# A change to a kernel

A Trainium2 kernel in raw Bass. Each change is traced through the code before it is run; then its result is given, and at the end why.

## The inputs

From the reference program:

~~~python
D_MODEL = 1024
BATCH = 1
SEQ = 1024
DEPTH = 1
DEC_BATCH = 1
DEC_SEQ = 64
PAST_LEN = 2048
CHUNK = 64
HEAD_DIM = 64
N_HEADS_A = 8
N_IDX_HEADS = 8
IDX_DIM = 64
TOPK_MAX = 256
N_HEADS_B = 8
N_KV_B = 2
GROUP_B = N_HEADS_B // N_KV_B
WINDOW = 128
WINDOW_CHUNKS = WINDOW // CHUNK
NUM_BUCKETS = 32
MAX_DISTANCE = 1024
D_FF = 4 * D_MODEL
EPS = 1e-6
Q_BLOCK = 128
NEG_INF = -1e30
WIDTH_A = N_HEADS_A * HEAD_DIM
WIDTH_B = N_HEADS_B * HEAD_DIM
SPLITS = (WIDTH_A, HEAD_DIM, HEAD_DIM, N_IDX_HEADS * IDX_DIM, IDX_DIM, N_IDX_HEADS,
          WIDTH_B, N_KV_B * HEAD_DIM, N_KV_B * HEAD_DIM, D_MODEL, D_MODEL)
IN_COLS = sum(SPLITS)
kernel_name = 'hybrid_stream_dsa_swa_step'
_drawn_inputs = setup_inputs
def setup_inputs(seed: int = 0) -> dict:
    key = jax.random.key(seed)
    ks = jax.random.split(key, 24)
    f32 = jnp.float32
    def nrm(k, shape, s):
        return jax.random.normal(k, shape, f32) * s
    w_c = min(WINDOW, PAST_LEN)
    return {
        'x_prompt': nrm(ks[0], (BATCH, SEQ, D_MODEL), 1.0),
        'x_sample': nrm(ks[1], (DEC_BATCH, DEC_SEQ, D_MODEL), 1.0),
        'cache_k_a': nrm(ks[2], (DEPTH, DEC_BATCH, PAST_LEN, HEAD_DIM), 1.0),
        'cache_v_a': nrm(ks[3], (DEPTH, DEC_BATCH, PAST_LEN, HEAD_DIM), 1.0),
        'cache_kidx': nrm(ks[4], (DEPTH, DEC_BATCH, PAST_LEN, IDX_DIM), 1.0),
        'cache_k_win': nrm(ks[5], (DEPTH, DEC_BATCH, w_c, N_KV_B, HEAD_DIM), 1.0),
        'cache_v_win': nrm(ks[6], (DEPTH, DEC_BATCH, w_c, N_KV_B, HEAD_DIM), 1.0),
        'c_prompt': nrm(ks[7], (BATCH, D_MODEL), 1.0),
        'c_sample': nrm(ks[8], (DEC_BATCH, D_MODEL), 1.0),
        'w_ada': nrm(ks[9], (DEPTH, D_MODEL, 6 * D_MODEL), 0.5 * D_MODEL ** -0.5),
        'b_ada': nrm(ks[10], (DEPTH, 6 * D_MODEL), 0.02),
        'g_norm1': 1.0 + nrm(ks[11], (DEPTH, D_MODEL), 0.05),
        'w_in': nrm(ks[12], (DEPTH, D_MODEL, IN_COLS), D_MODEL ** -0.5),
        'w_oa': nrm(ks[13], (DEPTH, WIDTH_A, D_MODEL), WIDTH_A ** -0.5),
        'w_ob': nrm(ks[14], (DEPTH, WIDTH_B, D_MODEL), WIDTH_B ** -0.5),
        'w_out': nrm(ks[15], (DEPTH, D_MODEL, D_MODEL), D_MODEL ** -0.5),
        'sinks': nrm(ks[16], (DEPTH, N_HEADS_B), 1.0),
        'rel_table': nrm(ks[17], (NUM_BUCKETS, N_HEADS_A + N_HEADS_B), 0.5),
        'g_norm2': 1.0 + nrm(ks[18], (DEPTH, D_MODEL), 0.05),
        'w_up': nrm(ks[19], (DEPTH, D_MODEL, D_FF), D_MODEL ** -0.5),
        'w_down': nrm(ks[20], (DEPTH, D_FF, D_MODEL), D_FF ** -0.5),
        'g_final': 1.0 + nrm(ks[21], (D_MODEL,), 0.05),
    }
def setup_inputs(seed=0):
    import zlib
    import numpy as np
    out = dict(_drawn_inputs(seed))
    spreads = {}
    factors = {'cache_k_a': 3.769,
     'cache_v_a': 3.176,
     'cache_kidx': 3.468,
     'sinks': 22.651,
     'rel_table': 4.677}
    for name, (base, spread) in spreads.items():
        noise = np.random.default_rng([zlib.crc32(name.encode()), seed]).standard_normal(out[name].shape)
        drawn = base * np.exp(spread * noise) if base else spread * noise
        out[name] = jnp.asarray(drawn.astype(out[name].dtype))
    for name, factor in factors.items():
        out[name] = (out[name] * factor).astype(out[name].dtype)
    return out
~~~

## The kernel

This version passes the check below. Parts that the changes do not touch are left out, as marked.

~~~python
from contextlib import ExitStack, contextmanager
import concourse.bass as bass
from concourse import mybir
F32 = mybir.dt.float32
F32R = mybir.dt.float32r
I32 = mybir.dt.int32
ALU = mybir.AluOpType
ACT = mybir.ActivationFunctionType
AX = mybir.AxisListType.X
P = 128
DM = 1024
SEQ = 1024
DEC = 64
PAST = 2048
CHUNK = 64
HD = 64
TOPK = 256
NBUCKETS = 32
# ... lines 19 to 24 left out
TOK = SEQ + DEC
KT = DM // P
NT = 9
NBLK = SEQ // P
SKEYS = PAST + DEC
GROUPS = [(0, 364), (364, 362), (726, 362)]
ACTW = KT * TOK
REL0 = SKEYS
RELS = SKEYS + P
NBANK = 6
# ... lines 35 to 63 left out
class Count:
    def __init__(self, n=0):
        self.n = n
    def next(self, k=1):
        self.n = self.n + k
        return self.n
# ... lines 70 to 112 left out
def hybrid_step(nc, x_prompt, x_sample, cache_k_a, cache_v_a, cache_kidx, cache_k_win, cache_v_win,
# ... lines 114 to 117 left out
    with ExitStack() as ctx:
# ... lines 119 to 126 left out
        A, B, C = 0, 2 * ACTW, 4 * ACTW
        W = 5 * ACTW
        S = W + 6 * 1024
        w_raw = [at(f"w_raw{s}", [P, 1024], F32, W + 1024 * s) for s in range(2)]
        w_hi = [at(f"w_hi{s}", [P, 1024], F32R, W + 2048 + 1024 * s) for s in range(2)]
        w_lo = [at(f"w_lo{s}", [P, 1024], F32R, W + 4096 + 1024 * s) for s in range(2)]
# ... lines 133 to 140 left out
        ident = keep("ident", [P, P])
        swap_at = small[0]
        swap = keep("swap", [P, P])
        swap_r = keep("swap_r", [P, P], F32R)
        diag_r = keep("diag_r", [P, P], F32R)
        z_out_at = small[0]
        z_out = keep("z_out", [P, 2, TOK])
# ... lines 148 to 154 left out
        row_sq = keep("row_sq", [P, NT])
# ... lines 156 to 182 left out
        x_sq = at("x_sq", [P, DM], F32, B + 13312)
        vec_rows = at("vec_rows", [80, P], F32, B + 14336)
        table_sb = at("table_sb", [NBUCKETS, 16], F32, B + 14464)
        onehot = at("onehot", [NBUCKETS, RELS], F32, B + 14480)
# ... lines 187 to 193 stand in the diff
        kI_lo = at("kI_lo", [P, TOK], F32R, B + 1088)
        kIS_hi = at("kIS_hi", [P, PAST], F32R, B + 2176)
        kIS_lo = at("kIS_lo", [P, PAST], F32R, B + 4224)
        kidx_tok = at("kidx_tok", [P, NT, HD], F32, B + 8512)
        qI_hl = [at(f"qI_hl{s}", [P, 2 * QTOK], F32R, B + 9088 + 2 * QTOK * s) for s in range(2)]
        cacheI = at("cacheI", [P, 16, 2, HD], F32, B + 12416)
        relu_d = [at(f"relu_d{s}", [P, 1024], F32, B + 14464 + 1024 * s) for s in range(2)]
        score = at("score", [P, SEL_W], F32, C)
        selmask = at("selmask", [P, SEL_W], F32R, C)
# ... lines 203 to 266 left out
        psum = ctx.enter_context(nc.psum_tensor("psum", [P, 8, 512], F32))
        psum_w = psum[:, :, :].rearrange("p b c -> p (b c)")
        def bank(b, n=512, rows=slice(0, P)):
            return psum_w[rows, 512 * b:512 * b + n]
        zT = nc.dram_tensor("zT_scratch", (NTILE * P, TOK), F32, kind="Internal")
        xTd = nc.dram_tensor("xT_scratch", (DM, TOK), F32, kind="Internal")
        relF = nc.dram_tensor("rel_bias_scratch", (16, RELS), F32, kind="Internal")
        names = {}
        def sem(name):
            if name not in names:
                names[name] = ctx.enter_context(nc.semaphore(name))
            return names[name]
# ... lines 279 to 315 left out
        for pr in range(4):
            pieces += [(n, 2 * pr, SEL_OFF[b], 0, P * (b + 1)) for n, b in enumerate(SEL_BLOCKS)]
            pieces += [(NSEL - 1, pr, SEL_SAMPLE, c0, min(1024, SKEYS - c0)) for c0 in range(0, SKEYS, 1024)]
            pieces += [(n, 2 * pr + 1, SEL_OFF[b], 0, P * (b + 1)) for n, b in enumerate(SEL_BLOCKS)]
        NPIECE = len(pieces)
        PER_PAIR = NPIECE // 4
        LAST_SAMPLE = max(n for n, p in enumerate(pieces) if p[0] == NSEL - 1)
        last_of = [max(n for n, p in enumerate(pieces) if p[0] == g) for g in range(NSEL)]
# ... lines 324 to 330 stand in the diff
            for g in range(3):
                m = min(m for m in range(PER_PAIR) if steps_done(pr, m) >= KT * (g + 1))
                beside_at.setdefault(PER_PAIR * pr + m + 1, []).append((pr, g))
        def q_groups(n):
            grp = pieces[n][0]
            last = TOK if grp == NSEL - 1 else P * (SEL_BLOCKS[grp] + 1)
            return 3 * (n // PER_PAIR) + next(g + 1 for g, (c0, w) in enumerate(GROUPS) if last <= c0 + w)
# ... lines 338 to 345 stand in the diff
            return bank(6 + (NA + j) % 2, 512, slice(0, 2))[:, 2 * P:3 * P]
        def q_spans(g, odd):
            c0, n = GROUPS[g]
# ... lines 349 to 353 left out
        def sel_cols(n):
            if n < NSEL - 1:
                return slice(SEL_OFF[SEL_BLOCKS[n]], SEL_OFF[SEL_BLOCKS[n]] + P * (SEL_BLOCKS[n] + 1)), slice(0, P)
            return slice(SEL_SAMPLE, SEL_SAMPLE + SKEYS), slice(0, DEC)
        @block.sync
        def _(sp):
            jobs = Count()
            raw_in = sem("raw_in0"), sem("raw_in1")
            def twice(dst, make_src, signal):
# ... lines 363 to 395 stand in the diff
                    sp.dma_start(dst, src).then_inc(raw_in[slot], 16)
            def tiles(slot, k=KT):
                return w_raw[slot][:, :].rearrange("p (k n) -> p k n", k=k)
            def cols(w, width, col, k=KT):
                return bass.AP(w.tensor, col, [[width, P], [P * width, k], [1, 1024 // k]])
# ... lines 401 to 404 left out
                with loop(sp, trips, {jobs: 2}) as i:
                    for u in range(2):
                        load_in(t0, u, i)
# ... lines 408 to 420 stand in the diff
                sp.dma_start(cacheI[:, :, half, :], cache_kidx[0, 0].rearrange("(t p) d -> p t d", p=P))\
                    .then_inc(sem("cacheI_in"), 16)
            load_tile(IDX_TILES[1], 1)
# ... lines 424 to 437 left out
            def load_q(hh):
# ... lines 439 to 441 left out
                twice(lambda r: q_raw[r, :], lambda half: bass.AP(zT, row * TOK, [[TOK, HD], [1, TOK]]), sem("q_in"))
# ... lines 443 to 460 left out
            for slot in range(2):
                sp.wait_ge(sem(f"z_stored{slot}"), 16 * 7)
            twice(lambda r: kA_raw[r, :], lambda half: bass.AP(zT, T_KV * P * TOK, [[TOK, HD], [1, TOK]]), sem("kA_in"))
# ... lines 464 to 473 left out
            for slot in range(2):
                sp.wait_ge(sem(f"z_stored{slot}"), 16 * 15)
# ... lines 476 to 478 left out
            for dst_p, dst_s, tok, c0 in ((k_a_p, k_a_s, kv_tok, 0), (v_a_p, v_a_s, kv_tok, HD)):
                sp.dma_start(rows(dst_p), tok[:, 0:NBLK, c0:c0 + HD]).then_inc(stored, 16)
                sp.dma_start(dst_s[0, 0], tok[0:DEC, NBLK, c0:c0 + HD]).then_inc(stored, 16)
# ... lines 482 to 503 left out
            for half in range(2):
                r = slice(64 * half, 64 * half + 64)
                sp.dma_start(biasBS[r, :, :], bass.AP(relF, (8 + half) * RELS + REL0 - P - (DEC - 1),
                                                      [[1, DEC], [2 * RELS, 4], [1, 3 * CHUNK]])).then_inc(sem("biasBS_in"), 16)
            def load_ada_chunk(j):
                if j >= 2:
                    sp.wait_ge(sem("ada_used"), 4 + j - 1)
# ... lines 511 to 548 left out
            sp.dma_start(xT[:, :, :], bass.AP(xTd, 0, [[TOK, P], [P * TOK, KT], [1, TOK]])).then_inc(sem("xT_in"), 16)
# ... lines 550 to 558 left out
            sp.dma_start(g_fin[:, :], bass.AP(g_final.tensor, 0, [[0, P], [1, DM]])).then_inc(sem("gfin_in"), 16)
            for t in range(NT):
# ... lines 561 to 565 left out
            sp.wait_ge(sem("out_stored"), 16 * 12)
        @block.gpsimd
        def _(pl):
            jobs = Count()
# ... lines 570 to 579 stand in the diff
                pl.tensor_tensor(w_lo[slot][:, :], w_raw[slot][:, :], w_hi[slot][:, :].bitcast(F32),
                                 ALU.subtract).then_inc(sem("w_split"), 1)
            def splits(trips, body, dmas=1):
                per = {jobs: body, hi_made: body, raw_in[0]: 8 * body * dmas, raw_in[1]: 8 * body * dmas}
                with loop(pl, trips, per):
# ... lines 585 to 596 stand in the diff
            splits(8, 2)
            pl.wait_ge(sem("w_split"), 2 + jobs.n)
            for hh in range(16):
                q = q_hl[q_slot(hh)]
                pl.wait_ge(sem("q_hi"), hh + 1)
                pl.tensor_tensor(q[64:P, :], q_raw[64:P, ::-1], q[64:P, :].bitcast(F32), ALU.subtract)\
                    .then_inc(sem("q_split"), 1)
                pl.wait_ge(sem("q_split"), hh + 1)
                if hh % 2 == 1:
                    pair = hh // 2
                    if pair >= 2:
                        pl.wait_ge(sem("piece_made"), through(starts[pair - 1]))
                    for half in range(2):
                        pl.tensor_copy(q_pair[pair_slot(pair)][:, 64 * half:64 * half + 64],
                                       q_hl[q_slot(hh - 1 + half)][:, 0:DEC].bitcast(F32)).then_inc(sem("q_pair_done"), 1)
                    pl.wait_ge(sem("q_pair_done"), hh + 1)
# ... lines 613 to 616 left out
        def _(pe):
            uses = Count()
            jobs = Count()
            def group_product(slot, kt, wk, wc, a_hi, a_lo, ak, c0, n, b, first=False, ready=None):
                whi = w_hi[slot][:, :].rearrange("p (k n) -> p k n", k=kt)
                wlo = w_lo[slot][:, :].rearrange("p (k n) -> p k n", k=kt)
                pe.wait_ge(sem("bank_free"), uses.next())
                for m, (k, a) in enumerate(zip(wk, ak)):
# ... lines 625 to 629 left out
                    if first and m == 0:
                        pe.wait_ge(sem("acc_full"), uses.n)
                        pe.sem_inc(sem("w_used"), 1)
                ins.then_inc(sem("acc_full"), 1)
            def start_job():
                pe.wait_ge(sem("w_split"), 2 + jobs.next())
            per = {jobs: 2, uses: 6}
            def project(trips):
                with loop(pe, trips, dict(per)) as i:
                    for u in range(2):
                        start_job()
                        for g, (c0, n) in enumerate(GROUPS):
# ... lines 642 to 656 stand in the diff
                pe.wait_ge(sem("ada_out"), n)
                for k in range(KT):
# ... lines 659 to 676 stand in the diff
                for m in range(n):
                    ins = pe.transpose(bank(6, 2 * m + 2)[:, 2 * m:2 * m + 2], mod_rows[:, (c0 + m) * P:(c0 + m + 1) * P],
# ... lines 679 to 697 stand in the diff
                                       cacheI[:, 8 * m + k, :, :].rearrange("p a d -> p (a d)"), ident[:, :])
                ins.then_inc(sem("cacheI_turned"), 1)
            def project_tile(u, between=None):
                start_job()
                for g, (c0, n) in enumerate(GROUPS):
                    pe.wait_ge(sem("h_lo_done"), -(-(c0 + n) // P))
# ... lines 704 to 716 stand in the diff
                                   ident[0:HD + 8, 0:HD + 8])
            ins.then_inc(sem("kidx_turned"), 1)
            def beside_step(pr, step):
                g, k = divmod(step, KT)
                c0, m = GROUPS[g]
                slot = pr % 2
                if k == 0 and g == 0:
                    start_job()
                if k == 0:
                    uses.next()
                    pe.wait_ge(sem("bank_free"), uses.n - (1 if pr == 0 and g == 0 else 3) + NBANK)
                    if pr == 3:
                        pe.wait_ge(sem("qI_lo"), 10 + g)
                for p, (w, x) in enumerate(((w_hi, h_hi), (w_hi, h_lo), (w_lo, h_hi))):
                    ins = pe.matmul(bank(4 + g, m), w[slot][:, k * P:k * P + P], x[:, k, c0:c0 + m],
                                    start=(k == 0 and p == 0), stop=(k == KT - 1 and p == 2))
                if k == 0 and g == 0:
                    pe.wait_ge(sem("acc_full"), uses.n)
                    pe.sem_inc(sem("w_used"), 1)
# ... lines 736 to 741 stand in the diff
            for n, (grp, h, _, c0, w) in enumerate(pieces):
                pr, m = divmod(n, PER_PAIR)
                pe.wait_ge(sem("qI_lo"), q_groups(n))
                if n >= 2:
                    pe.wait_ge(sem("relu_done"), n - 1)
                if grp < NSEL - 1:
                    q0 = P * SEL_BLOCKS[grp] - Q0
                    queries = qI_hl[pr % 2][:, (SEQ - Q0) * (h % 2) + q0:(SEQ - Q0) * (h % 2) + q0 + P]
                else:
                    queries = qI_hl[pr % 2][:, 2 * (SEQ - Q0):2 * QTOK]
# ... lines 752 to 766 left out
            pe.wait_ge(sem("bank_free"), uses.n + NBANK)
# ... lines 768 to 797 left out
            pe.wait_ge(sem("bank_free"), uses.n + NBANK)
# ... lines 799 to 878 left out
            def ada_chunk(j):
# ... lines 880 to 883 left out
                ins.then_inc(sem("ada_used"), 1)
# ... lines 885 to 966 left out
            def feed_forward(first):
                for d in range(4):
                    start_job()
                    for g, (c0, n) in enumerate(UP_GROUPS):
                        group_product(d % 2, KT, range(KT), slice(0, P), h2_hi, h2_lo, range(KT), c0, n, 3 * (d % 2) + g,
                                      first=(g == 0), ready=h2_ready if first and d == 0 and g == 0 else None)
                        if first and d == 0 and g == 1:
                            spread_mean()
                for d in range(4):
                    start_job()
                    for q in range(2):
                        for g, (c0, n) in enumerate(GROUPS):
                            if d == 0 and q == 0:
                                pe.wait_ge(sem("u_done"), u_made.n + (10 + g))
                            group_product(d % 2, 4, range(4), slice(q * P, q * P + P), u_hi, u_lo, range(4),
                                          c0, n, 3 * q + g, first=(q == 0 and g == 0))
            feed_forward(True)
            u_made.next(12)
            with loop(pe, 7, {jobs: 8, uses: 36, u_made: 12}):
                feed_forward(False)
            pe.wait_ge(sem("bank_free"), uses.n + NBANK)
            for t in range(NT):
# ... lines 989 to 991 left out
                for k in range(KT):
                    ins = pe.transpose(bank(2 * (t % 4), 1024, slice(0, n))[:, k * P:k * P + P], xT[:, k, t * P:t * P + n], ident[:, :])
                ins.then_inc(sem("fin_turned"), 1)
        @block.scalar
# ... lines 996 to 1012 stand in the diff
                ac.sem_inc(sem(f"z_stored{s}"), (32, 16)[s])
            def ada_out(n, slot):
                ac.wait_ge(sem("ada_used"), n + 1)
                ac.activation(mod_rows[:, bass.ds(n * 512, 512)] if not isinstance(n, int) else mod_rows[:, n * 512:n * 512 + 512],
# ... lines 1017 to 1024 stand in the diff
                ac.wait_ge(sem("x_turned"), t + 1)
                if t >= 2:
# ... lines 1027 to 1040 stand in the diff
            def z_tile(u, before, dst, select=False):
                ac.wait_ge(sem(f"z_stored{u}"), before)
                for g, (c0, n) in enumerate(GROUPS):
                    ac.wait_ge(sem("acc_full"), uses.next() + 1)
                    ac.activation(z_out[:, u, c0:c0 + n], bank(3 * u + g, n), ACT.Copy).then_inc(sem("bank_free"), 1)
                    if select and g != 1:
                        count_signs()
                ac.wait_ge(sem("bank_free"), uses.n + NBANK)
                ac.dma_start(dst, z_out[:, u, :]).then_inc(sem(f"z_stored{u}"), 16)
            def z_evacuate(t0, trips, select=False):
                with loop(ac, trips, {zs: 2, uses: 6, passes: 4 * select}) as i:
                    for u in range(2):
                        z_tile(u, zs.n * 8 + 16,
                               bass.AP(zT, i * (2 * P * TOK) + (t0 + u) * P * TOK, [[TOK, P], [1, TOK]]), select)
            def count_signs():
                ac.wait_ge(sem("thresh_ready"), passes.next())
                for g in range(DVE_SEL, NSEL):
                    c, r = sel_cols(g)
                    ins = ac.activation(sign_dump[g % 2][r, 0:c.stop - c.start], score[r, c], ACT.Sign, scale=-1.0,
                                        bias=thresh[r, g:g + 1].bitcast(F32), accum_out=count[r, g:g + 1])
                ins.then_inc(sem("signs_counted"), 1)
# ... lines 1062 to 1074 stand in the diff
                    r = slice(64 * odd, 64 * odd + 64)
# ... lines 1076 to 1085 stand in the diff
                    q_idx_hi(pr + 1, g, 4 + g)
                    return
                c0, n = GROUPS[g]
                ac.wait_ge(sem("acc_full"), uses.next() + 1)
                ac.activation(z_out[:, 1, c0:c0 + n], bank(4 + g, n), ACT.Copy).then_inc(sem("bank_free"), 1)
            for n, (grp, h, _, c0, w) in enumerate(pieces):
                for pr, g in beside_at.get(n, []):
                    beside_out(pr, g)
# ... lines 1094 to 1097 left out
                if n == LAST_SAMPLE + 2:
                    ac.wait_ge(sem("weighed"), LAST_SAMPLE + 1)
                    ac.activation(half_sum[0:DEC, :], score[DEC:P, SEL_SAMPLE:SEL_W], ACT.Copy).then_inc(sem("half_copied"), 1)
            for pr, g in beside_at.get(NPIECE, []):
                beside_out(pr, g)
            ac.wait_ge(sem("bank_free"), uses.n + NBANK)
            ac.dma_start(bass.AP(zT, T_KV * P * TOK, [[TOK, P], [1, TOK]]), z_out[:, 1, :]).then_inc(sem("z_stored1"), 16)
# ... lines 1105 to 1117 left out
            def q_hi(hh):
# ... lines 1119 to 1122 left out
                ac.activation(q_hl[q_slot(hh)][:, :], q_raw[:, ::-1], ACT.Copy).then_inc(sem("q_hi"), 1)
# ... lines 1124 to 1135 left out
            def copy_turned(g, before, n):
# ... lines 1137 to 1141 left out
                ac.activation(probT[1][:, 0:n], bank(5, n), ACT.Copy).then_inc(sem("turn_read1"), 1)
            def turn_hi(pair, part):
# ... lines 1144 to 1146 left out
                for g, tl in units[starts[pair + 1] - 1]["turn"][part:part + 1]:
                    c0, n = tl[0] * P, min(4 * P, TOK - tl[0] * P)
                    ac.wait_ge(sem(f"turned{g % 2}"), g // 2 + 1)
                    ac.activation(blocks(y_hi[br][:, m, c0:c0 + n], n), forward(bank(4 + g % 2, n), n), ACT.Copy).then_inc(sem("turn_hi"), 1)
# ... lines 1151 to 1183 left out
            with loop(ac, 4, {mixes: 6, gates: 32}) as i:
                for u in range(2):
                    ac.wait_ge(sem(f"gate_in{u}"), gates.n + 32)
                    ac.activation(gate[u][:, :, :], gate[u][:, :, :], ACT.Sigmoid).then_inc(sem("gates_ready"), 1)
                    for g, (c0, n) in enumerate(GROUPS):
                        ac.wait_ge(sem("mix_summed"), mixes.next())
# ... lines 1190 to 1192 left out
            for m in range(KT):
                ac.wait_ge(sem("bank_free"), sums.next(3))
                if m == 0:
                    ac.wait_ge(sem("mod_done"), 2)
                    ac.activation(h2_hi[:, :, 0:2], modT[:, 24:32, :], ACT.Copy).then_inc(sem("h2_hi_done"), 1)
# ... lines 1198 to 1201 left out
                ac.activation(sq_tmp[:, :], xT[:, m, :], ACT.Square).then_inc(sem("squared"), 1)
# ... lines 1203 to 1206 left out
            with loop(ac, 8, {us: 12}):
                for d in range(4):
                    for g, (c0, n) in enumerate(GROUPS):
                        s = (3 * d + g) % 2
                        ac.wait_ge(sem("u_scaled"), us.next())
# ... lines 1212 to 1216 left out
                        ac.activation(u_sq[:, s, 0:n], u_relu[:, s, 0:n], ACT.Square).then_inc(sem("u_squared"), 1)
                        ac.wait_ge(sem("u_squared"), us.n)
                        ac.activation(u_hi[:, d, c0:c0 + n], u_sq[:, s, 0:n], ACT.Copy).then_inc(sem("u_hi_done"), 1)
            def fin_square(t):
                n = P if t < NBLK else DEC
                ac.wait_ge(sem("fin_turned"), t + 1)
                ac.activation(y_sq[t % 2][0:n, :], bank(2 * (t % 4), 1024, slice(0, n)), ACT.Square,
                              accum_out=fin_sq[0:n, t:t + 1]).then_inc(sem("fin_squared"), 1)
# ... lines 1225 to 1232 left out
        def _(dv):
            chain = Count()
            uses = Count()
            def link(ins):
                ins.then_inc(sem("dve_step"), 1)
                dv.wait_ge(sem("dve_step"), chain.next())
            dv.wait_ge(sem("vec_turned"), 1)
            dv.tensor_copy(vecT[:, :], bank(7, 80)).then_inc(sem("vec_done"), 1)
            dv.wait_ge(sem("sig_done"), 1)
            dv.wait_ge(sem("vec_done"), 1)
# ... lines 1243 to 1248 left out
            dv.sem_inc(sem("sink_ready"), 1)
# ... lines 1250 to 1259 left out
            def normalise_x(t):
                n = P if t < NBLK else DEC
                dv.wait_ge(sem("x_squared"), t + 1)
                dv.tensor_scalar(row_sq[0:n, t:t + 1], row_sq[0:n, t:t + 1], 1.0 / DM, EPS, ALU.mult, ALU.add)\
                    .then_inc(sem("x_mean"), 1)
# ... lines 1265 to 1273 stand in the diff
            gain(gain1, 1, 48)
            dv.sem_inc(sem("mod_done"), 1)
            for t in range(NT):
                n = P if t < NBLK else DEC
                s = int(t == NBLK)
                dv.wait_ge(sem("xn_turned"), t + 1)
                if t >= 2:
                    dv.wait_ge(sem("h_lo_done"), t - 1)
                for k in range(KT):
# ... lines 1283 to 1300 stand in the diff
                for odd in range(2):
                    r = slice(64 * odd, 64 * odd + 64)
                    for a, e, o in q_spans(g, odd):
                        ins = dv.tensor_tensor(qI_hl[pair % 2][64 - 64 * odd:P - 64 * odd, o:o + e - a], bank(b, 512, r)[:, a:e],
                                               qI_hl[pair % 2][r, o:o + e - a].bitcast(F32), ALU.subtract)
                ins.then_inc(sem("qI_lo"), 1)
# ... lines 1307 to 1314 stand in the diff
            for odd in range(2):
                dv.tensor_scalar(w_tok[64 * odd:64 * odd + 64, NBLK, 0:4], by_tile[0:DEC, NBLK, HD + odd:HD + 8:2], 8 ** -0.5,
                                 None, ALU.mult)
            dv.tensor_copy(kidx_tok[:, 0:NBLK, :], by_tile[:, 0:NBLK, 0:HD])
# ... lines 1319 to 1324 stand in the diff
                        q_idx_lo(pr + 1, g, 4 + g)
                out = score[:, col + c0:col + c0 + w]
                tile = SEL_BLOCKS[grp] if grp < NSEL - 1 else NBLK
# ... lines 1328 to 1351 left out
            with loop(dv, SEL_BITS, {chain: 5, passes: 1}):
                link(dv.tensor_scalar(cand[:, :], key_bits[:, :], bit[:, 0:1], None, ALU.bitwise_or))
                decode(thresh[:, :], cand[:, :]).then_inc(sem("thresh_ready"), 1)
                dv.wait_ge(sem("thresh_ready"), passes.next())
# ... lines 1356 to 1405 left out
            for m, tok in ((0, kv_tok), (2, vb_tok)):
# ... lines 1407 to 1412 left out
                dv.tensor_copy(tok[0:DEC, NBLK, :], bank(6, P, slice(0, DEC))).then_inc(sem("tok_done"), 1)
# ... lines 1414 to 1424 left out
            def biased(u, between=None):
# ... lines 1426 to 1464 left out
                else:
                    h, pr = u["heads"][0], u["pair"]
# ... lines 1467 to 1543 left out
            dv.sem_inc(sem("mod_done"), 1)
            dv.sem_inc(sem("mixed"), 6)
            uses.n = 3 * 32
            mixes, gates = Count(), Count()
            with loop(dv, 4, {uses: 12, mixes: 6, gates: 2}) as i:
                for u in range(2):
                    dv.wait_ge(sem("gates_ready"), gates.next())
                    for g, (c0, n) in enumerate(GROUPS):
                        s = (3 * u + g) % 2
                        dv.wait_ge(sem("acc_full"), uses.next() + 1)
                        dv.tensor_tensor(mixA[s][:, 0:n], bank(2 * g, n), gate[u][:, 0, c0:c0 + n], ALU.mult)\
                            .then_inc(sem("bank_free"), 1)
                        dv.wait_ge(sem("acc_full"), uses.next() + 1)
                        dv.tensor_tensor(mixB[s][:, 0:n], bank(2 * g + 1, n), gate[u][:, 1, c0:c0 + n], ALU.mult)\
                            .then_inc(sem("bank_free"), 1)
                        dv.wait_ge(sem("bank_free"), uses.n + NBANK)
                        dv.tensor_tensor(mixS[s][:, 0:n], mixA[s][:, 0:n], mixB[s][:, 0:n], ALU.add)\
                            .then_inc(sem("mix_summed"), 1)
                        dv.wait_ge(sem("m_hi_done"), mixes.next())
# ... lines 1563 to 1566 left out
            def add_scaled(m, part, g, b):
# ... lines 1568 to 1576 left out
                ins.then_inc(sem("bank_free"), 1)
            dv.memset(ones[:, :], 1.0).then_inc(sem("ones_ready"), 1)
            dv.memset(sq_sum[:, :], 0.0).then_inc(sem("sq_added"), 1)
            for m in range(KT):
                for g in range(3):
                    dv.wait_ge(sem("acc_full"), uses.next() + 1)
# ... lines 1583 to 1610 left out
            with loop(dv, 8, {uses: 36, relus: 12}):
                for d in range(4):
                    for g, (c0, n) in enumerate(GROUPS):
                        k = 3 * d + g
                        dv.wait_ge(sem("acc_full"), uses.next() + 1)
# ... lines 1616 to 1621 left out
                        dv.sem_inc(sem("bank_free"), 1)
# ... lines 1623 to 1625 left out
                for d in range(4):
                    for q in range(2):
                        for g in range(3):
                            dv.wait_ge(sem("acc_full"), uses.next() + 1)
                            add_scaled(2 * d + q, 5, g, 3 * q + g)
                dv.wait_ge(sem("bank_free"), uses.n + NBANK)
# ... lines 1632 to 1668 left out
~~~

## The check

Each version is built for the chip and then run in the instruction-level simulator with its race detector on. The run must end, and the outputs must be finite and agree with the reference within bounds. A version can fail by a data race, a semaphore race, a deadlock, NaN or inf, wrong values, a read of memory that it has not written, or a refusal by the build. The simulator fills memory that was never written with NaN and refuses most reads of bytes that still belong to an earlier tile.

## Change 1, to the kernel above

~~~diff
--- before.py
+++ after.py
@@ -187,7 +187,7 @@
         bias_rows = at("bias_rows", [16, RELS], F32, A)
         mod_rows = at("mod_rows", [2, 2 * DM], F32, C)
         x_tok = [at(f"x_tok{s}", [P, DM], F32, x_at) for s, x_at in
-                 enumerate((C + 6144, C + 7168, B + 8192, B + 9216, z_out_at, z_out_at + 1024))]
+                 enumerate((C + 6144, C + 7168, B + 8192, B + 9216, z_out_at, z_out_at + 1024, C + 2048, C + 3072, C + 4096))]
         h_hi = at("h_hi", [P, KT, TOK], F32R, A)
         h_lo = at("h_lo", [P, KT, TOK], F32R, A + ACTW)
         kI_hi = at("kI_hi", [P, TOK], F32R, B)
@@ -324,7 +324,7 @@
         def last_same(n):
             return max((m for m in range(n) if pieces[m][0] == pieces[n][0] and pieces[m][3] == pieces[n][3]), default=None)
         def steps_done(pr, m):
-            first = 4 if pr == 0 else 0
+            first = KT if pr == 0 else 0
             return min(3 * KT, first + (3 * KT - first) * (m + 1) // PER_PAIR)
         beside_at = {}
         for pr in range(4):
@@ -338,8 +338,9 @@
         def seq_spans(g):
             c0, n = GROUPS[g]
             return [(c0, n, 0)] if c0 + n <= SEQ else [(c0, SEQ - c0, 0), (SEQ, c0 + n - SEQ, 1)]
-        XRING = len(x_tok)
-        AHEAD = 4
+        REL_BANKS = [2, 3, 4, 5, 7]
+        XTURNS = [[0], [1, 2], [3, 4, 5], [6, 7, 8]]
+        IDX_BANKS = {(0, 0): 6, (1, 0): 7, (0, 1): 0, (1, 1): 1, (0, 2): 4, (1, 2): 5}
         IDX_TILES = [T_QI + 1, T_QI + 2, T_QI + 3, T_KV]
         NADA = 4 * DM // P
         def ada_out_at(j):
@@ -363,33 +364,31 @@
                 for half in range(2):
                     sp.dma_start(dst(slice(64 * half, 64 * half + 64)), make_src(half)).then_inc(signal, 16)
             sp.dma_start(ident[:, :], ident_in).then_inc(sem("ident_in"), 16)
-            sp.dma_start(swap[:, :], swap_in).then_inc(sem("swap_in"), 16)
+            for src, r0, n in ((c_prompt, 64, 8), (c_sample, 72, 8), (b_ada, 0, 48), (g_norm1, 48, 8), (g_norm2, 56, 8)):
+                sp.dma_start(vec_rows[r0:r0 + n, :], bass.AP(src.tensor, 0, [[P, n], [1, P]])).then_inc(sem("vec_in"), 16)
             sp.dma_start(onehot[:, :], onehot_in).then_inc(sem("table_in"), 16)
             sp.dma_start(table_sb[:, :], rel_table).then_inc(sem("table_in"), 16)
-            for src, r0, n in ((b_ada, 0, 48), (g_norm1, 48, 8), (g_norm2, 56, 8), (c_prompt, 64, 8), (c_sample, 72, 8)):
-                sp.dma_start(vec_rows[r0:r0 + n, :], bass.AP(src.tensor, 0, [[P, n], [1, P]])).then_inc(sem("vec_in"), 16)
+            sp.dma_start(swap[:, :], swap_in).then_inc(sem("swap_in"), 16)
             sp.dma_start(sink_b[:, :], bass.AP(sinks.tensor, 0, [[0, P], [1, 8]])).then_inc(sem("sink_in"), 16)
             def load_ada(n, slot):
                 sp.dma_start(ada_w[slot][:, :, :],
                              bass.AP(w_ada.tensor, n * 512, [[6 * DM, P], [P * 6 * DM, KT], [1, 512]]))\
                     .then_inc(sem(f"ada_in{slot}"), 16)
             def load_x(t):
-                if t >= XRING:
-                    sp.wait_ge(sem("xn_turned"), t - XRING + 1)
                 src = x_prompt[0, t * P:t * P + P, :] if t < NBLK else x_sample[0, :, :]
-                sp.dma_start(x_tok[t % XRING][0:(P if t < NBLK else DEC), :], src).then_inc(sem(f"x_in{t % XRING}"), 16)
+                sp.dma_start(x_tok[t][0:(P if t < NBLK else DEC), :], src).then_inc(sem(f"x_in{t}"), 16)
             def store_xT(t):
                 n = P if t < NBLK else DEC
                 sp.wait_ge(sem("xT_staged"), t + 1)
                 sp.dma_start(bass.AP(xTd, t * P, [[TOK, P], [P * TOK, KT], [1, n]]),
                              xT_out[t % 2][:, :, 0:n]).then_inc(sem(f"xT_stored{t % 2}"), 16)
-            for n in range(4):
-                load_x(n)
-                if n >= 2:
-                    sp.wait_ge(sem("ada_used"), n - 1)
-                load_ada(n, n % 2)
-                if n >= 2:
-                    store_xT(n - 2)
+            load_x(0)
+            load_ada(0, 0)
+            for t in range(1, 5):
+                load_x(t)
+            load_ada(1, 1)
+            for t in range(5, NT):
+                load_x(t)
             def load_w(slot, srcs):
                 sp.wait_ge(sem("w_split"), jobs.next())
                 for dst, src in srcs:
@@ -408,13 +407,14 @@
             def load_tile(t, slot):
                 load_in(t - slot, slot)
             load_tile(T_KI, 0)
-            for t in range(4, XRING):
-                load_x(t)
             load_tile(T_QI, 1)
-            for t in range(2, NT):
+            for n in range(2, 4):
+                store_xT(2 * n - 4)
+                store_xT(2 * n - 3)
+                sp.wait_ge(sem("ada_used"), n - 1)
+                load_ada(n, n % 2)
+            for t in range(4, NT):
                 store_xT(t)
-                if XRING <= t + 4 < NT:
-                    load_x(t + 4)
             load_tile(IDX_TILES[0], 0)
             sp.wait_ge(sem("h_lo_done"), NT)
             for half in range(2):
@@ -570,10 +570,11 @@
             raw_in = [Count(), Count()]
             hi_made = Count()
             pl.sem_inc(sem("w_split"), 2)
-            def split(slot, dmas=1):
+            def split(slot, dmas=1, fresh=False):
                 j = jobs.next()
                 pl.wait_ge(sem(f"raw_in{slot}"), raw_in[slot].next(16 * dmas))
-                pl.wait_ge(sem("w_used"), j)
+                if not fresh:
+                    pl.wait_ge(sem("w_used"), j)
                 pl.sem_inc(sem("split_begun"), 1)
                 pl.tensor_copy(w_hi[slot][:, :], w_raw[slot][:, :]).then_inc(sem("w_hi_made"), 1)
                 pl.wait_ge(sem("w_hi_made"), hi_made.next())
@@ -585,12 +586,14 @@
                     for u in range(body):
                         split(u % 2, dmas)
             split(0)
+            split(1, fresh=True)
+            pl.wait_ge(sem("w_split"), 4)
             for t in range(NT):
                 n = P if t < NBLK else DEC
                 pl.wait_ge(sem("h_hi_done"), t + 1)
                 pl.tensor_tensor(h_lo[:, :, t * P:t * P + n], h_f[t % 2][:, :, 0:n],
                                  h_hi[:, :, t * P:t * P + n].bitcast(F32), ALU.subtract).then_inc(sem("h_lo_done"), 1)
-            for n in range(1, 6):
+            for n in range(2, 6):
                 split(n % 2)
             splits(2, 2)
             splits(3, 2)
@@ -642,15 +645,17 @@
                             group_product(u, KT, range(KT), slice(0, P), h_hi, h_lo, range(KT), c0, n, 3 * u + g, first=(g == 0))
             pe.sem_inc(sem("w_used"), 1)
             pe.sem_inc(sem("acc_full"), 1)
-            pe.wait_ge(sem("table_in"), 32)
-            n_rel = RELS // 5
-            for m in range(5):
-                ins = pe.matmul(bank(m, n_rel, slice(0, 16)), table_sb[:, :], onehot[:, n_rel * m:n_rel * (m + 1)],
-                                start=True, stop=True)
-            ins.then_inc(sem("rel_made"), 1)
             pe.wait_ge(sem("ident_in"), 16)
             pe.wait_ge(sem("vec_in"), 16 * 5)
             pe.transpose(bank(7, 80), vec_rows[:, :], ident[0:80, 0:80]).then_inc(sem("vec_turned"), 1)
+            pe.wait_ge(sem("table_in"), 32)
+            n_rel = RELS // 5
+            for m, b in enumerate(REL_BANKS):
+                if b == 7:
+                    pe.wait_ge(sem("vec_done"), 1)
+                ins = pe.matmul(bank(b, n_rel, slice(0, 16)), table_sb[:, :], onehot[:, n_rel * m:n_rel * (m + 1)],
+                                start=True, stop=True)
+            ins.then_inc(sem("rel_made"), 1)
             pe.wait_ge(sem("silu_done"), 1)
             def ada(n, in_count, slot):
                 pe.wait_ge(sem(f"ada_in{slot}"), in_count)
@@ -659,18 +664,19 @@
                     ins = pe.matmul(bank(6 + slot, 512, slice(0, 2)), siluT[:, k::KT], ada_w[slot][:, k, :],
                                     start=(k == 0), stop=(k == KT - 1))
                 ins.then_inc(sem("ada_used"), 1)
-            pe.wait_ge(sem("rel_copied"), 1)
             def turn_x(t):
                 n = P if t < NBLK else DEC
-                pe.wait_ge(sem(f"x_in{t % XRING}"), 16 * (t // XRING + 1))
+                pe.wait_ge(sem(f"x_in{t}"), 16)
                 if t >= 1:
                     pe.wait_ge(sem("xT_staged"), t)
                 for k in range(KT):
-                    ins = pe.transpose(bank(0, 1024)[:, k * P:k * P + n], x_tok[t % XRING][0:n, k * P:k * P + P],
-                                       ident[0:n, 0:n])
+                    ins = pe.transpose(bank(0, 1024)[:, k * P:k * P + n], x_tok[t][0:n, k * P:k * P + P], ident[0:n, 0:n])
                 ins.then_inc(sem("x_turned"), 1)
-            for n in range(AHEAD):
-                turn_x(n)
+            for n, turns in enumerate(XTURNS):
+                for t in turns:
+                    turn_x(t)
+                if n == 1:
+                    pe.wait_ge(sem("rel_copied"), 1)
                 ada(n, 16 * (n // 2 + 1), n % 2)
             def turn_mod(c0, n, out_count):
                 pe.wait_ge(sem("ada_out"), out_count)
@@ -679,19 +685,44 @@
                                        ident[0:2, 0:2])
                 ins.then_inc(sem("mod_turned"), 1)
             turn_mod(0, 16, 1 + 4)
-            for t in range(NT):
+            def turn_normed(t):
                 n = P if t < NBLK else DEC
                 pe.wait_ge(sem("x_normed"), t + 1)
                 if t >= 2:
                     pe.wait_ge(sem("h_f_done"), t - 1)
                 for k in range(KT):
-                    ins = pe.transpose(bank(2 + 2 * (t % 2), 1024)[:, k * P:k * P + n],
-                                       x_tok[t % XRING][0:n, k * P:k * P + P], ident[0:n, 0:n])
+                    ins = pe.transpose(bank(2 + 2 * (t % 2), 1024)[:, k * P:k * P + n], x_tok[t][0:n, k * P:k * P + P],
+                                       ident[0:n, 0:n])
                 ins.then_inc(sem("xn_turned"), 1)
-                if t + AHEAD < NT:
-                    turn_x(t + AHEAD)
+            def index_steps(u, g, ks):
+                c0, n = GROUPS[g]
+                for k in ks:
+                    if k == 0:
+                        if g == 0:
+                            start_job()
+                        pe.wait_ge(sem("bank_free"), uses.next())
+                        pe.wait_ge(sem("h_lo_done"), -(-(c0 + n) // P))
+                    for p, (w, x) in enumerate(((w_hi, h_hi), (w_hi, h_lo), (w_lo, h_hi))):
+                        ins = pe.matmul(bank(IDX_BANKS[u, g], n), w[u][:, k * P:k * P + P], x[:, k, c0:c0 + n],
+                                        start=(k == 0 and p == 0), stop=(k == KT - 1 and p == 2))
+                    if k == 0 and (u, g) in ((0, 0), (1, 2)):
+                        pe.wait_ge(sem("acc_full"), uses.n)
+                        pe.sem_inc(sem("w_used"), 1)
+                if k == KT - 1:
+                    ins.then_inc(sem("acc_full"), 1)
+            for t in range(6):
+                turn_normed(t)
             pe.wait_ge(sem("xT_staged"), NT)
             pe.wait_ge(sem("mod_done"), 1)
+            index_steps(0, 0, range(4))
+            turn_normed(6)
+            index_steps(0, 0, range(4, KT))
+            turn_normed(7)
+            index_steps(1, 0, range(KT))
+            turn_normed(8)
+            for g in (1, 2):
+                for u in range(2):
+                    index_steps(u, g, range(KT))
             def turn_cache(m):
                 for k in range(8):
                     ins = pe.transpose(bank(6, 1024)[:, k * P:k * P + P],
@@ -704,13 +735,10 @@
                     group_product(u, KT, range(KT), slice(0, P), h_hi, h_lo, range(KT), c0, n, 3 * u + g, first=(g == 0))
                     if between:
                         between(g)
-            project_tile(0)
             pe.wait_ge(sem("cacheI_in"), 32)
+            pe.wait_ge(sem("bank_free"), NBANK + 2)
             turn_cache(0)
-            project_tile(1)
-            pe.wait_ge(sem("kIS_lo_done"), 1)
-            turn_cache(1)
-            pe.wait_ge(sem("bank_free"), NBANK + 3)
+            pe.wait_ge(sem("bank_free"), NBANK + 5)
             for t in range(NT):
                 n = P if t < NBLK else DEC
                 ins = pe.transpose(bank(0, 1152, slice(0, n))[:, t * P:t * P + HD + 8], z_out[0:HD + 8, 0, t * P:t * P + n],
@@ -736,6 +764,10 @@
                 if k == KT - 1:
                     ins.then_inc(sem("acc_full"), 1)
             for step in range(4):
+                beside_step(0, step)
+            pe.wait_ge(sem("kIS_lo_done"), 1)
+            turn_cache(1)
+            for step in range(4, KT):
                 beside_step(0, step)
             pe.wait_ge(sem("kIS_lo_done"), 2)
             pe.wait_ge(sem("w_tok_done"), 1)
@@ -996,17 +1028,17 @@
         def _(ac):
             zs = Count()
             uses = Count()
-            ac.wait_ge(sem("rel_made"), 1)
-            for m in range(5):
-                n = RELS // 5
-                ins = ac.activation(bias_rows[:, n * m:n * m + n], bank(m, n, slice(0, 16)), ACT.Copy)
-            ins.then_inc(sem("rel_copied"), 1)
-            ac.wait_ge(sem("rel_copied"), 1)
-            ac.dma_start(relF.ap(), bias_rows[:, :]).then_inc(sem("rel_stored"), 16)
             ac.wait_ge(sem("vec_done"), 1)
             ac.activation(sig_c[:, :], vecT[:, 64:80], ACT.Sigmoid).then_inc(sem("sig_done"), 1)
             ac.wait_ge(sem("swap_in"), 16)
             ac.activation(swap_r[:, :], swap[:, :], ACT.Copy, scale=-NEG_R).then_inc(sem("swap_r_done"), 1)
+            ac.wait_ge(sem("rel_made"), 1)
+            for m, b in enumerate(REL_BANKS):
+                n = RELS // 5
+                ins = ac.activation(bias_rows[:, n * m:n * m + n], bank(b, n, slice(0, 16)), ACT.Copy)
+            ins.then_inc(sem("rel_copied"), 1)
+            ac.wait_ge(sem("rel_copied"), 1)
+            ac.dma_start(relF.ap(), bias_rows[:, :]).then_inc(sem("rel_stored"), 16)
             ac.sem_inc(sem("ada_out"), 1)
             ac.sem_inc(sem("bank_free"), NBANK)
             for s in range(2):
@@ -1017,8 +1049,8 @@
                               bank(6 + slot, 512, slice(0, 2)), ACT.Copy).then_inc(sem("ada_out"), 1)
             def x_stats(t):
                 n = P if t < NBLK else DEC
-                ac.wait_ge(sem(f"x_in{t % XRING}"), 16 * (t // XRING + 1))
-                ac.activation(x_sq[0:n, :], x_tok[t % XRING][0:n, :], ACT.Square, accum_out=row_sq[0:n, t:t + 1])\
+                ac.wait_ge(sem(f"x_in{t}"), 16)
+                ac.activation(x_sq[0:n, :], x_tok[t][0:n, :], ACT.Square, accum_out=row_sq[0:n, t:t + 1])\
                     .then_inc(sem("x_squared"), 1)
                 ac.wait_ge(sem("x_mean"), t + 1)
                 ac.activation(row_rstd[0:n, t:t + 1], row_sq[0:n, t:t + 1], ACT.Sqrt).then_inc(sem("x_root"), 1)
@@ -1027,14 +1059,13 @@
                     ac.wait_ge(sem(f"xT_stored{t % 2}"), 16 * (t // 2))
                 ac.activation(xT_out[t % 2][:, :, 0:n], bank(0, 1024).rearrange("p (k c) -> p k c", k=KT)[:, :, 0:n],
                               ACT.Copy).then_inc(sem("xT_staged"), 1)
-            for n in range(AHEAD):
-                x_stats(n)
+            for n, turns in enumerate(XTURNS):
+                for t in turns:
+                    x_stats(t)
                 ada_out(n, n % 2)
             ac.wait_ge(sem("rel_stored"), 16)
-            for t in range(NT):
+            def h_high(t):
                 n = P if t < NBLK else DEC
-                if t + AHEAD < NT:
-                    x_stats(t + AHEAD)
                 ac.wait_ge(sem("h_f_done"), t + 1)
                 ac.activation(h_hi[:, :, t * P:t * P + n], h_f[t % 2][:, :, 0:n], ACT.Copy).then_inc(sem("h_hi_done"), 1)
             passes = Count()
@@ -1062,13 +1093,6 @@
             def keys_hi(dst, src, read, value, signal):
                 ac.wait_ge(sem(read), value)
                 ac.activation(dst, src, ACT.Copy, scale=HD ** -0.5).then_inc(sem(signal), 1)
-            for g, (c0, n) in enumerate(GROUPS):
-                c = slice(c0, c0 + n)
-                ac.wait_ge(sem("acc_full"), uses.next() + 1)
-                ac.activation(kI_hi[0:64, c], bank(g, n, slice(0, 64)), ACT.Copy, scale=HD ** -0.5)
-                ac.activation(kI_hi[64:P, c], bank(g, n, slice(0, 64)), ACT.Copy, scale=HD ** -0.5)
-                ac.activation(z_out[0:HD + 8, 0, c], bank(g, n, slice(0, HD + 8)), ACT.Copy).then_inc(sem("kI_hi_done"), 1)
-            keys_hi(kIS_hi[:, 0:1024], bank(6, 1024), "cacheI_turned", 1, "kIS_hi_done")
             def q_idx_hi(pair, g, b):
                 ac.wait_ge(sem("acc_full"), uses.next() + 1)
                 for odd in range(2):
@@ -1076,10 +1100,25 @@
                     for a, e, o in q_spans(g, odd):
                         ins = ac.activation(qI_hl[pair % 2][r, o:o + e - a], bank(b, 512, r)[:, a:e], ACT.Copy)
                 ins.then_inc(sem("qI_hi"), 1)
+            def k_idx_hi(g, b):
+                c0, n = GROUPS[g]
+                c = slice(c0, c0 + n)
+                ac.wait_ge(sem("acc_full"), uses.next() + 1)
+                ac.activation(kI_hi[0:64, c], bank(b, n, slice(0, 64)), ACT.Copy, scale=HD ** -0.5)
+                ac.activation(kI_hi[64:P, c], bank(b, n, slice(0, 64)), ACT.Copy, scale=HD ** -0.5)
+                ac.activation(z_out[0:HD + 8, 0, c], bank(b, n, slice(0, HD + 8)), ACT.Copy).then_inc(sem("kI_hi_done"), 1)
+            for t in range(7):
+                h_high(t)
             ac.wait_ge(sem("xT_stored0"), 16 * 5)
             ac.wait_ge(sem("xT_stored1"), 16 * 4)
-            for g in range(3):
-                q_idx_hi(0, g, 3 + g)
+            k_idx_hi(0, IDX_BANKS[0, 0])
+            h_high(7)
+            q_idx_hi(0, 0, IDX_BANKS[1, 0])
+            h_high(8)
+            for g in (1, 2):
+                k_idx_hi(g, IDX_BANKS[0, g])
+                q_idx_hi(0, g, IDX_BANKS[1, g])
+            keys_hi(kIS_hi[:, 0:1024], bank(6, 1024), "cacheI_turned", 1, "kIS_hi_done")
             keys_hi(kIS_hi[:, 1024:2048], bank(6, 1024), "cacheI_turned", 2, "kIS_hi_done")
             def beside_out(pr, g):
                 if pr < 3:
@@ -1265,9 +1304,9 @@
                 dv.wait_ge(sem("x_root"), t + 1)
                 link(dv.reciprocal(row_rstd[0:n, t:t + 1], row_rstd[0:n, t:t + 1]))
                 dv.wait_ge(sem("x_turned"), t + 1)
-                x = x_tok[t % XRING][0:n, :]
+                x = x_tok[t][0:n, :]
                 dv.tensor_scalar(x, x, row_rstd[0:n, t:t + 1], None, ALU.mult).then_inc(sem("x_normed"), 1)
-            for t in range(AHEAD):
+            for t in range(NT):
                 normalise_x(t)
             dv.wait_ge(sem("mod_turned"), 1)
             mod_out(0, 16, [bank(6, 32)[:, s::2] for s in range(2)])
@@ -1283,18 +1322,16 @@
                     ins = dv.tensor_scalar(h_f[t % 2][:, k, 0:n], bank(2 + 2 * (t % 2), 1024)[:, k * P:k * P + n],
                                            gain1[:, k, s:s + 1], modT[:, k, s:s + 1], ALU.mult, ALU.add)
                 ins.then_inc(sem("h_f_done"), 1)
-                if t + AHEAD < NT:
-                    normalise_x(t + AHEAD)
             def keys_lo(dst, src, hi, made, value, signal):
                 dv.wait_ge(sem(made), value)
                 dv.scalar_tensor_tensor(dst, src, HD ** -0.5, hi.bitcast(F32), ALU.mult, ALU.subtract).then_inc(sem(signal), 1)
-            for g, (c0, n) in enumerate(GROUPS):
-                c, key = slice(c0, c0 + n), bank(g, n, slice(0, 64))
+            def k_idx_lo(g, b):
+                c0, n = GROUPS[g]
+                c, key = slice(c0, c0 + n), bank(b, n, slice(0, 64))
                 dv.wait_ge(sem("kI_hi_done"), g + 1)
                 dv.scalar_tensor_tensor(kI_lo[64:P, c], key, HD ** -0.5, kI_hi[0:64, c].bitcast(F32), ALU.mult, ALU.subtract)
                 dv.scalar_tensor_tensor(kI_lo[0:64, c], key, HD ** -0.5, kI_hi[0:64, c].bitcast(F32), ALU.mult, ALU.subtract)\
                     .then_inc(sem("bank_free"), 1)
-            keys_lo(kIS_lo[:, 0:1024], bank(6, 1024), kIS_hi[:, 0:1024], "kIS_hi_done", 1, "kIS_lo_done")
             qs = Count()
             def q_idx_lo(pair, g, b):
                 dv.wait_ge(sem("qI_hi"), qs.next())
@@ -1307,8 +1344,9 @@
                 dv.wait_ge(sem("qI_lo"), qs.n)
                 dv.sem_inc(sem("bank_free"), 1)
             for g in range(3):
-                q_idx_lo(0, g, 3 + g)
-            keys_lo(kIS_lo[:, 1024:2048], bank(6, 1024), kIS_hi[:, 1024:2048], "kIS_hi_done", 2, "kIS_lo_done")
+                k_idx_lo(g, IDX_BANKS[0, g])
+                q_idx_lo(0, g, IDX_BANKS[1, g])
+            keys_lo(kIS_lo[:, 0:1024], bank(6, 1024), kIS_hi[:, 0:1024], "kIS_hi_done", 1, "kIS_lo_done")
             dv.wait_ge(sem("kidx_turned"), 1)
             by_tile = bank(0, 1152).rearrange("p (t c) -> p t c", t=NT)
             dv.tensor_scalar(w_tok[:, 0:NBLK, :], by_tile[:, 0:NBLK, HD:HD + 8], 8 ** -0.5, None, ALU.mult)
@@ -1319,6 +1357,7 @@
             dv.tensor_copy(kidx_tok[0:DEC, NBLK, :], by_tile[0:DEC, NBLK, 0:HD]).then_inc(sem("w_tok_done"), 1)
             dv.wait_ge(sem("w_tok_done"), 1)
             dv.sem_inc(sem("kidx_done"), 1)
+            keys_lo(kIS_lo[:, 1024:2048], bank(6, 1024), kIS_hi[:, 1024:2048], "kIS_hi_done", 2, "kIS_lo_done")
             for n, (grp, h, col, c0, w) in enumerate(pieces):
                 for pr, g in beside_at.get(n, []):
                     if pr < 3:
~~~

### Trace

1. Hunks in order.
 - `x_tok`: three more buffers at `C + 2048`, `C + 3072`, `C + 4096`, 1024 words each.
 - `steps_done`: first is `KT` for pair 0.
 - Constants: `XRING`, `AHEAD` go; `REL_BANKS`, `XTURNS`, `IDX_BANKS` come.
 - sync: small loads reordered; all nine x loads unguarded; `store_xT`/`load_ada` moved after `load_tile(T_QI, 1)`; semaphores `x_in0..8`.
 - gpsimd: `split(1, fresh=True)` moved ahead of the h_lo loop.
 - tensor: vec transpose before rel matmuls; `turn_x` grouped by `XTURNS`; `turn_normed` interleaved with `index_steps`; `turn_cache` moved; eight beside steps before the pieces.
 - scalar: rel copy after sigmoid and swap; `k_idx_hi`/`q_idx_hi` interleaved with `h_high`.
 - vector: all nine `normalise_x` first; k/q alternating; the second `keys_lo` after `w_tok`.

2. Addresses. ACTW = 8*1088 = 8704, so B = 17408, C = 34816, W = 43520. `mod_rows` is C..C+2048. The new buffers are C+2048..C+5120 and the old first two C+6144..C+8192: no overlap among these. No printed early tensor lies in C+2048..C+5120. The places of `h_f`, `xT_out` and `ada_w` are in left-out lines 156 to 182; this cannot be closed from the printed code.

3. Does the start-up chain close? PE transposes vec_rows into bank 7 (`vec_turned`), vector copies and raises `vec_done`, and scalar does the sigmoid. The rel matmuls take banks 2,3,4,5, and 7 only after `pe.wait_ge(sem("vec_done"), 1)`. Scalar waits `swap_in`, whose DMA is issued with no wait before it, then `rel_made`. `turn_x` uses banks 0 and 1, `ada(0)` bank 6: none in REL_BANKS. `ada(1)` uses bank 7 after `rel_copied`. Banks 2 to 5 are next written by `turn_normed`, later still. Closed.

4. Could sync's new order deadlock? Sync issues x0..x8, ada 0 and 1, then T_KI and T_QI, waiting w_split 1 and 2, met by `pl.sem_inc(sem("w_split"), 2)`. Then stores 0 and 1, `ada_used` 1, load ada 2, stores 2 and 3, `ada_used` 2, load ada 3, stores 4..8.
 PE runs x0, ada0, x1, x2, ada1, x3..x5, ada2, x6..x8, ada3. Store 1 needs xT_staged 2, made after ada0, which used the first load. `x_stats(5)` needs xT_stored1 at 32 from store 3, which needs xT_staged 4, before ada2. `x_stats(6)` needs xT_stored0 at 48 from store 4, which follows `ada_used` 2, met by ada1. `x_stats(8)` needs store 6. Scalar's order is the same XTURNS, so `ada_out(n)` never stands ahead of its `ada(n)`. No cycle. Each `x_in{t}` has one DMA, so 16 has one source.

5. Vector: `normalise_x(t)` waits x_squared, x_root and x_turned before writing x in place, so the scalar square and the PE transpose have read it. All nine finish before `mod_turned`; PE reaches `turn_mod` without needing any x_normed. Closed.

6. w_split and w_used. Initial w_split 2; `split(0)` makes 3, `split(1)` 4; `start_job` asks 3 and 4. The skipped wait w_used ≥ 2 protects `w_hi[1]`/`w_lo[1]`, which has no earlier reader. The added wait for 4 is met by gpsimd's own splits.
 `(0,0)` raises w_used to 2. At `(1,2)`, uses.n = 6 and acc_full ≥ 6 (initial 1) means uses 1..5 ended, job 1's `(0,2)` among them, so w_used 3 releases slot 0 properly. Beside step 0 has uses.n = 7; acc_full 7 means `(1,2)` ended before w_used 4 frees slot 1. Closed.

7. Index products and banks. Uses 1..6 are (0,0),(1,0),(0,1),(1,1),(0,2),(1,2) on banks 6,7,0,1,4,5; bank_free waits 1..6 are met by the initial 6. Who last held each bank?
 - 6: mod_out, closed by `mod_done` 1. 7: ada 3 was read before ada_out 5, which `turn_mod` awaited.
 - 0, 1: closed by `xT_staged` NT.
 - 4, 5: `turn_normed(7)`, read by h_f of t=7. Group 2 waits h_lo_done ceil(1088/128) = 9, behind all h_f. Closed.
 Groups 0 and 1 wait 3 and 6 (364 and 726 columns), covering their h tiles. The split first group uses bank 6 while `turn_normed(6)` writes banks 2 and 3; the TensorE tile there does not touch bank 6, and the Trainium skill says first_mm clears only its own bank. acc_full is incremented only when k is 7.

8. Interleaving of engines: PE (0,0) needs h_lo_done 3; scalar has made h_high 0..2 by then. Scalar `h_high(6)` needs `turn_normed(6)`, after only four k steps. `k_idx_hi(0)` needs acc_full 2, which PE gives without tile 7. `q_idx_hi(0,0)` needs 3; PE needs h_f_done 6 for `turn_normed(7)`, given. `turn_normed(8)` needs h_f_done 7. h_high(8) then lets gpsimd reach h_lo_done 9 for group 2. Vector's tile 8 needs h_lo_done 7. Nothing loops.

9. Early overwrites: `k_idx_hi(0)` writes `z_out[0:72, 0, 0:364]`, over x_tok[4]; group 2 reaches into x_tok[5]. `turn_normed(4)` and `(5)` precede (0,0) on PE, and the Trainium skill says matmuls start and complete in program order, so acc_full 2 covers them. `qI_hl[0]` starts at B+9088, over x_tok[2] and x_tok[3]: same closure. Both xT_stored waits stand before `k_idx_hi(0)`, so every xT_out store is done. Whether kI_hi (B..B+364) or qI_hl[0] can meet an `h_f` slot still in use for tiles 7 and 8 depends on the left-out place of h_f.

10. Frees: vector frees k0,q0,k1,q1,k2,q2 in use order. `NBANK + 2` before `turn_cache(0)` covers banks 6 and 7. `NBANK + 5` covers all of k, hence z_out complete, and banks 0 and 1; bank 2's last reader was h_f 8, earlier on vector. Scalar's acc_full order matches too: 2..7.

11. Second cache half: beside steps 0..3 accumulate in bank 4 after bank_free 7-1+6 = 12. `turn_cache(1)` rewrites banks 6 and 7 after `kIS_lo_done` 1. Vector gives that before kidx work; its second `keys_lo` waits kIS_hi_done 2, which scalar makes after cacheI_turned 2. Steps 4..7 finish group 0; bank 6 for group 2 starts at step 16, behind `kIS_lo_done` 2. start_job needs w_split 5: gpsimd split(2), w_used 3, IDX tile 0 loaded on w_split 3. Closed.

12. Pair 0 now starts at 8; `steps_done(0, -1)` also gives 8. beside_at puts (0,0) at piece 1, and scalar and vector both take it before that piece's work; acc_full 8 is already due. The PE step loop is in left-out lines 752 to 766, so its use of the new start is not shown.

13. Operands: transposes and matmuls keep their dtypes and partition starts; `REL_BANKS` slices are 448 columns, inside a bank. Three more semaphores are needed; the total cannot be formed.

14. Weighing: every printed wait, count and bank closes. The riskiest new accesses are x_tok[6..8] in C and the early kI_hi/qI_hl writes in B beside a live h_f; what is printed is closed by acc_full and the xT_stored waits, with h_f's address the remaining doubt. If that failed it would show as a data race. The forecast is a pass.

Verdict before the run: it passes the check (chance of passing: 75 in 100).

### Result

The version passed the check. It also gave the right result on a Trainium2 chip.

## Why change 1 passed

A near version failed with a data race:

~~~text
PsumBankConflict: PSUM bank conflict (core 0): PE WRITE(psum) and the earlier DVE READ(psum) both use PSUM bank 6, partitions 0-31, and nothing orders them: the earlier instruction is DVE instruction #113 and engine PE is only synchronized with DVE instructions through #111.
[cut]
~~~

From that version to this one:

~~~diff
--- before.py
+++ after.py
@@ -737,4 +737,5 @@
                         between(g)
             pe.wait_ge(sem("cacheI_in"), 32)
+            pe.wait_ge(sem("bank_free"), NBANK + 2)
             turn_cache(0)
             pe.wait_ge(sem("bank_free"), NBANK + 5)
~~~

The easiest place to break is `turn_cache(0)`: it transposes into `bank(6, 1024)`, which is banks 6 and 7. Under the new `IDX_BANKS` those banks hold the group 0 index products, `(0, 0): 6` and `(1, 0): 7`, read by vector in `k_idx_lo` and `q_idx_lo`.

The line `pe.wait_ge(sem("bank_free"), NBANK + 2)` keeps it right. With NBANK 6 it asks for 8. Scalar supplies 6; vector's first two frees are the key product (7) and then the query product (8), each after its last read. The six index products themselves wait only for 1 to 6, which the initial 6 meets, so they order nothing against those reads.

The near version lacks only this line. Its message has a PE write on bank 6 meeting an earlier DVE read, instruction #113, with PE synchronized only through #111. The pair is likely a transpose of `turn_cache(0)` and a bank 6 read in `k_idx_lo`. PE knew vector's progress through `h_lo_done`, which reaches back to the h_f work before those reads. `cacheI_in` adds no later vector event, and the `NBANK + 5` wait comes after the transposes.

The deciding rule comes from the message and the Trainium skill's PSUM page: two engines on one bank and quadrant need an order.

The trace in hindsight. Step 10 decided it: "`NBANK + 2` before `turn_cache(0)` covers banks 6 and 7", and the recount gives the same, 6 + 2 = 8, both group 0 products freed. It did not say that the earlier `bank_free` waits, 1 to 6, order no vector read. Steps 2 and 9 left the place of `h_f` open, and step 12 left the PE step loop open, because the lines are left out. The pass settles these doubts for the simulator, and the chip run gave the right result. Step 13's semaphore total is settled by the build.

To carry over. When products move to new PSUM banks, check every later writer of those banks for a wait that counts the new readers' frees; waits met by a semaphore's initial credit order nothing against those reads.
